# A change to a kernel

A Trainium2 kernel in raw Bass. Each change is traced through the code before it is run; then its result is given, and at the end why.

## The inputs

From the reference program:

~~~python
D_MODEL = 1024
BATCH = 1
SEQ = 256
DEPTH = 1
DEC_BATCH = 1
DEC_SEQ = 1024
PAST_LEN = 128
MIX_WIDTH = D_MODEL
ATTN_WIDTH = MIX_WIDTH // 2
FOURIER_WIDTH = MIX_WIDTH - ATTN_WIDTH
N_ATTN_HEADS = 4
ATTN_HEAD_V = ATTN_WIDTH // N_ATTN_HEADS
ATTN_HEAD_QK = ATTN_HEAD_V // 2
N_FOURIER_GROUPS = 4
FOURIER_GROUP = FOURIER_WIDTH // N_FOURIER_GROUPS
IN_PROJ_WIDTH = 3 * ATTN_WIDTH + FOURIER_WIDTH
Q_BLOCK = 128
PEER_HEADS = 8
PEER_N_KEYS = 128
PEER_N_EXPERTS = PEER_N_KEYS * PEER_N_KEYS
PEER_QUERY_DIM = 128
PEER_HALF = PEER_QUERY_DIM // 2
PEER_TOPK = 16
TOKEN_BLOCK = 128
LN_EPS = 1e-5
RMS_EPS = 1e-5
DEEPNORM_ALPHA = (2 * DEPTH) ** 0.25
DEEPNORM_BETA = (8 * DEPTH) ** -0.25
kernel_name = 'hybrid_diffattn_fnet_peer_encoder'
_drawn_inputs = setup_inputs
def setup_inputs(seed: int = 0) -> dict:
    key = jax.random.key(seed)
    ks = jax.random.split(key, 24)
    f32 = jnp.float32
    def nrm(k, shape, scale):
        return jax.random.normal(k, shape, f32) * scale
    col_scale = jnp.concatenate([jnp.ones((2 * ATTN_WIDTH,), f32),
                                 jnp.full((ATTN_WIDTH + FOURIER_WIDTH,), DEEPNORM_BETA, f32)])
    return {
        'x_prompt': nrm(ks[0], (BATCH, SEQ, D_MODEL), 1.0),
        'x_sample': nrm(ks[1], (DEC_BATCH, DEC_SEQ, D_MODEL), 1.0),
        'ln_in_g': 1.0 + nrm(ks[2], (D_MODEL,), 0.02),
        'ln_in_b': nrm(ks[3], (D_MODEL,), 0.02),
        'w_in': nrm(ks[4], (DEPTH, D_MODEL, IN_PROJ_WIDTH), D_MODEL ** -0.5) * col_scale,
        'lambda_q1': nrm(ks[5], (DEPTH, ATTN_HEAD_QK), 0.1),
        'lambda_k1': nrm(ks[6], (DEPTH, ATTN_HEAD_QK), 0.1),
        'lambda_q2': nrm(ks[7], (DEPTH, ATTN_HEAD_QK), 0.1),
        'lambda_k2': nrm(ks[8], (DEPTH, ATTN_HEAD_QK), 0.1),
        'subln_g': 1.0 + nrm(ks[9], (DEPTH, ATTN_HEAD_V), 0.02),
        'w_fourier': nrm(ks[10], (DEPTH, N_FOURIER_GROUPS, FOURIER_GROUP, FOURIER_GROUP),
                         FOURIER_GROUP ** -0.5 * DEEPNORM_BETA),
        'b_fourier': nrm(ks[11], (DEPTH, N_FOURIER_GROUPS, FOURIER_GROUP), 0.02),
        'w_out': nrm(ks[12], (DEPTH, MIX_WIDTH, D_MODEL), MIX_WIDTH ** -0.5 * DEEPNORM_BETA),
        'ln1_g': 1.0 + nrm(ks[13], (DEPTH, D_MODEL), 0.02),
        'ln1_b': nrm(ks[14], (DEPTH, D_MODEL), 0.02),
        'peer_wq': nrm(ks[15], (DEPTH, D_MODEL, PEER_HEADS * PEER_QUERY_DIM), D_MODEL ** -0.5),
        'peer_subkeys': nrm(ks[16], (DEPTH, PEER_HEADS, 2, PEER_N_KEYS, PEER_HALF), PEER_HALF ** -0.5),
        'peer_u': nrm(ks[17], (DEPTH, PEER_N_EXPERTS, D_MODEL), D_MODEL ** -0.5),
        'peer_v': nrm(ks[18], (DEPTH, PEER_N_EXPERTS, D_MODEL), DEEPNORM_BETA),
        'ln2_g': 1.0 + nrm(ks[19], (DEPTH, D_MODEL), 0.02),
        'ln2_b': nrm(ks[20], (DEPTH, D_MODEL), 0.02),
    }
def setup_inputs(seed=0):
    import zlib
    import numpy as np
    out = dict(_drawn_inputs(seed))
    spreads = {}
    factors = {}
    for name, (base, spread) in spreads.items():
        noise = np.random.default_rng([zlib.crc32(name.encode()), seed]).standard_normal(out[name].shape)
        drawn = base * np.exp(spread * noise) if base else spread * noise
        out[name] = __import__('jax').numpy.asarray(drawn.astype(out[name].dtype))
    for name, factor in factors.items():
        out[name] = (out[name] * factor).astype(out[name].dtype)
    return out
~~~

## The kernel

This version passes the check below. Parts that the changes do not touch are left out, as marked.

~~~python
from collections import namedtuple
from contextlib import ExitStack
import numpy as np
import concourse.bass as bass
from concourse import mybir
F32 = mybir.dt.float32
U32 = mybir.dt.uint32
F32R = mybir.dt.float32r
BF16 = mybir.dt.bfloat16
ALU = mybir.AluOpType
ACT = mybir.ActivationFunctionType
AX = mybir.AxisListType
P = 128
D = 1024
DC = D // P
S_PROMPT, S_SAMPLE = 256, 1024
NT = (S_PROMPT + S_SAMPLE) // P
T = NT * P
H = 4
HF = 4
DQK = 64
PH = 8
NK = 128
TOPK = 16
NSLOT = PH * TOPK
# ... lines 26 to 31 left out
NT_P = S_PROMPT // P
DIST_W = 2 * S_SAMPLE - P
RING = 8
NG_P, NG_S = 2, 3
NG = NG_P + NG_S
# ... lines 37 to 42 left out
assert FILL_BEFORE + ACTS_AT_UNIT * FILL_UNIT == NG_P * 128
ND = NT - NG
TD = ND * P
HN = TD // 2
ROUND = 4
# ... lines 48 to 53 stand in the diff
PIECES, GATES_A, GATES_B = 35, 25, 34
PIECES_AT = [7] * 5 + [0] + [6] * 5 + [5]
HELD_AT = [0, 6]
RING_1 = 5
PHASE_2 = (NH - 1) * 2 * NSLOT
assert NR == HALF_AT[-1] and sum(PIECES_AT) == NH * PIECES and len(PIECES_AT) <= NR
# ... lines 60 to 62 left out
ROWS = [(2, 3)] * (NT - NG)
LOOKED = [*range(NG, NT), NT_P]
SCORED = [*range(NT_P), *HELD, *LOOKED]
assert RING == RING_P and 2 * HN == TD and 2 * NSLOT % RING_P == 0
WIDE_A, NARROW_B = 4, 4
NCAND = WIDE_A * TOPK + (TOPK - WIDE_A) * NARROW_B
assert all(a < WIDE_A or b < NARROW_B for a in range(TOPK) for b in range(TOPK) if (a + 1) * (b + 1) <= TOPK)
NEG = -3.0e38
LAST = [*range(NT_P, NG), *(NG + t for t in (2, 3, 0, 1, 4))]
# ... lines 72 to 74 left out
Scratch = namedtuple("Scratch", "scur cand pick vals idf pabf iab eidf posu pshift pquot iu which")
def token_blocks():
# ... lines 77 to 83 stand in the diff
        def sb(name, at, cols, dt=F32):
            assert origin + 4 * (at + cols) <= nc.sbuf_usable_end
            return nc.alloc_sbuf_tensor_at(name, [P, cols], dt, offset=origin + 4 * at)
        def sem(name):
            return ctx.enter_context(nc.semaphore(name))
        BIG, XLN, QK, WB, GB, SM = 0, 20480, 30720, 40960, 49152, 51200
        big = sb("big", BIG, NT * 2 * D)
        xln = sb("xln", XLN, NT * D)
        qk = sb("qk", QK, DC * T)
        wbuf = sb("wbuf", WB, 8 * D)
        gb = sb("gb", GB, 2 * D)
        ident = sb("ident", SM, P)
        idx_sb = sb("idx_sb", SM + P, NG * P, U32)
        small = sb("small", SM + (NG + 1) * P, 1240)
        ah_sb, al_sb = sb("ah_sb", BIG, 4 * TD, F32R), sb("al_sb", BIG + 4 * TD, 4 * TD, F32R)
        peer_sb = sb("peer_sb", BIG + 8 * TD, 2 * D)
# ... lines 100 to 106 left out
        uh_sb = [sb(f"uh_sb{k}", a, D, F32R) for k, a in enumerate(u_at)]
        ul_sb = [sb(f"ul_sb{k}", a + D, D, F32R) for k, a in enumerate(u_at)]
        u_raw = [sb(f"u_raw{k}", a + D, D) for k, a in enumerate(u_at)]
# ... lines 110 to 116 left out
        xtb = [big[:, 0:2 * D].rearrange("p (c t) -> p c t", c=DC), big[:, 2 * D:10 * D].rearrange("p (c t) -> p c t", c=DC)]
# ... lines 118 to 190 left out
        def lookup_area(take, apart):
            scores = take(2 * PH * NK)
            room = take(PH * NCAND + NSLOT * TOPK // 2) if apart else scores[:, 0:PH * NCAND + NSLOT * TOPK // 2]
            return Scratch(
# ... lines 195 to 199 left out
                pabf=take(NSLOT).bitcast(BF16).rearrange("p (c s) -> p c s", c=2),
                iab=take(2 * NSLOT).rearrange("p (c s) -> p c s", c=2),
                eidf=room[:, 0:NSLOT],
                posu=take(NSLOT).bitcast(U32).rearrange("p (h k) -> p h k", h=PH),
                pshift=take(2 * NSLOT).bitcast(U32).rearrange("p (c s) -> p c s", c=2),
                pquot=take(2 * NSLOT).bitcast(BF16).rearrange("p (c s) -> p c s", c=4),
                iu=take(2 * PH * TOPK).bitcast(U32).rearrange("p (r k) -> p r k", r=2 * PH),
                which=take(TOPK * PH // 2).bitcast(BF16).rearrange("p (a h) -> p a h", a=TOPK))
        pre, look = lookup_area(wk, True), lookup_area(lk, False)
        iab = pre.iab
        hot = big[:, 10 * D:12 * D].rearrange("p (w b n) -> p w b n", w=2, b=8)
        slot_t = wk(3 * P).rearrange("p (w t) -> p w t", w=3)
        xq = wk(3 * NSLOT).bitcast(BF16).rearrange("p (q c s) -> p q c s", q=3, c=2)
# ... lines 213 to 219 stand in the diff
        idx = idx_sb[:, 0:NG * P].rearrange("p (t s) -> p t s", t=NG)
        fixed_p = [big[:, 0:D], big[:, D:2 * D], qk[:, 0:D], qk[:, D:2 * D]]
        ring_trunk = fixed_p + [xn[:, NT - KEPT + k, :] for k in range(KEPT)]
        ring_late = fixed_p + [big[:, (16 + k) * D:(17 + k) * D] for k in range(KEPT)]
        assert len(ring_trunk) == len(ring_late) == RING_P
        def row_p(n):
            return (ring_trunk if n < FILL_TRUNK else ring_late)[n % RING_P]
        act_p, coef_p, gact_p, gates_p = (big[:, 10 * D + 2 * k * NSLOT:10 * D + 2 * (k + 1) * NSLOT]
                                          .rearrange("p (t s) -> p t s", t=NG_P) for k in range(4))
        sum_p = big[:, 11 * D:12 * D]
        spread = [wbuf[:, :].rearrange("p (j t) -> p j t", j=NK), big[:, 0:8 * D].rearrange("p (j t) -> p j t", j=NK)]
        xh = xh_sb[:, :].rearrange("p (c t) -> p c t", c=DC)
        xl = xl_sb[:, :].rearrange("p (c t) -> p c t", c=DC)
        ah = ah_sb[:, :].rearrange("p (e t) -> p e t", e=ROUND)
        al = al_sb[:, :].rearrange("p (e t) -> p e t", e=ROUND)
        uh = [u[:, :].rearrange("p (c i) -> p c i", c=DC) for u in uh_sb]
        ul = [u[:, :].rearrange("p (c i) -> p c i", c=DC) for u in ul_sb]
        vh = vh_sb[:, :].rearrange("p (e d) -> p e d", e=ROUND)
        vl = vl_sb[:, :].rearrange("p (e d) -> p e d", e=ROUND)
        vr = v_raw[:, :].rearrange("p (e d) -> p e d", e=ROUND)
        g_in_two = [gate_sb[:, 0:TD], big[:, 8 * TD + 2 * D:9 * TD + 2 * D]]
        hid = [gate_sb[:, TD:2 * TD], gate_sb[:, 2 * TD:3 * TD]]
        act, coef, gact = (big[:, 9 * TD + 2 * D + k * NSLOT:9 * TD + 2 * D + (k + 1) * NSLOT] for k in range(3))
        assert 9 * TD + 2 * D + 3 * NSLOT <= 8 * D
        ring = [peer_sb[:, 0:D], xn[:, 0, :], xn[:, 1, :]] + [late_sb[:, k * D:(k + 1) * D] for k in range(5)]
# ... lines 245 to 252 stand in the diff
        acc = [twin[2], twin[3], twin[1], twin[0], twin[1]]
        assert len(acc) == ND
        act_psum = [t[:, :].rearrange("p (h n) -> p h n", h=2) for t in twin[:2]]
        def bank(n):
            return twin[n // 2][:, 512 * (n % 2):512 * (n % 2) + 512]
        def score_bank(t, c):
            return bank(4 * t + c if t < NT_P else (6 if t in (*HELD, *LOOKED[:2]) else 2) + c % 2)
        x_in = [sem(f"x_in{t}") for t in range(NT)]
        gain_in = [sem(f"gain_in{k}") for k in range(3)]
# ... lines 262 to 299 left out
        g_mm, g_ev = sem("g_mm"), sem("g_ev")
        g_out = [sem(f"g_out{m}") for m in range(2)]
# ... lines 302 to 307 stand in the diff
        vh_done, vl_done = sem("vh_done"), sem("vl_done")
        h_mm, hid_done = sem("h_mm"), sem("hid_done")
        gated, ah_done, al_done = sem("gated"), sem("ah_done"), sem("al_done")
# ... lines 311 to 317 left out
        merged_p = sem("merged_p")
# ... lines 319 to 322 left out
        y_done, y_out = sem("y_done"), sem("y_out")
        block = ctx.enter_context(nc.Block())
        turns, spent = [], [2 * NG_P * NSLOT // RING_P] * RING
        for n in range(2 * NG_S * NSLOT):
            k = n % (RING_1 if n < PHASE_2 else RING)
# ... lines 328 to 333 stand in the diff
            h = max(k for k in range(2 * NG_S) if HALF_AT[k] <= q)
# ... lines 335 to 341 stand in the diff
            looks = [("look", sum(pieces[:q]) + n) for n in range(pieces[q])]
            if q < HALF_AT[1] and HELD[0] == NT_P:
                return looks + slots
            both = sorted([((k + 0.5) / len(x), x[k]) for x in (slots, looks) for k in range(len(x))])
            return [what for _, what in both]
        def round_of(piece):
            return next(r for r in range(NR) if sum(PIECES_AT[:r + 1]) > piece)
        @block.sync
        def _(sp):
            w_in_v = w_in.rearrange("(c p) n -> p c n", p=P)
            w_out_v = w_out.rearrange("(c p) n -> p c n", p=P)
            wq_v = wq.rearrange("(c p) n -> p c n", p=P)
            def load_consts(b):
                cc, scn, wf, bf = four_c[b]
                sp.dma_start(cc, dft_chan[0]).then_inc(four_in, 16)
                sp.dma_start(scn, dft_chan[1]).then_inc(four_in, 16)
                sp.dma_start(wf, w_f.rearrange("g c e -> c g e")).then_inc(four_in, 16)
                sp.dma_start(bf, b_f.rearrange("g e -> e g"), allow_slow_non_contiguous=True).then_inc(four_in, 16)
            def load_gains(k, g, b):
                sp.dma_start(g_row, g.partition_broadcast(P)).then_inc(gain_in[k], 16)
                sp.dma_start(b_row, b.partition_broadcast(P)).then_inc(gain_in[k], 16)
# ... lines 363 to 372 left out
            for k in range(2):
                sp.dma_start(dft_p[:, k], dft_prompt[k].rearrange("(c p) s -> p c s", p=P)).then_inc(dft_in[k], 16)
            for a, v in enumerate((lq1, lk1, lq2, lk2)):
                sp.dma_start(lam4[:, a, :], v.partition_broadcast(P)).then_inc(lam_in, 16)
            sp.dma_start(sub_g, subln_g.partition_broadcast(P)).then_inc(lam_in, 16)
            sp.dma_start(w_out_p, w_out_v).then_inc(w_out_in, 16)
            sp.dma_start(sk_p, skt.rearrange("c d h n -> (c d) h n")).then_inc(sk_in, 16)
# ... lines 380 to 387 left out
            for k in range(KEPT):
                sp.dma_start(kept[k * P:(k + 1) * P, :], xn[:, NT - KEPT + k, :]).then_inc(kept_out, 16)
# ... lines 390 to 394 left out
            for n in (1, 2):
                for k in range(2):
# ... lines 397 to 400 left out
                    sp.dma_start(w2[:, k], dft_sample[k].rearrange("(c p) s -> p c s", p=P)[
# ... lines 402 to 411 left out
            for k in range(KEPT):
                sp.dma_start(xn[:, NT - KEPT + k, :], kept[k * P:(k + 1) * P, :]).then_inc(x_in[NT - KEPT + k], 16)
            sp.wait_ge(wo_mm, 2 * NT)
            for m in range(8):
                sp.dma_start(w8[:, m], wq_v[:, :, m * P:(m + 1) * P]).then_inc(block_in[m], 16)
# ... lines 417 to 427 stand in the diff
            g_by_i = gates.rearrange("j i t -> i j t")
            for m in range(2):
# ... lines 430 to 433 left out
            with sp.Fori(0, ND - 1) as i:
                for m in range(2):
# ... lines 436 to 445 stand in the diff
                sp.dma_start(g_in_two[c % 2], gates[c]).then_inc(g_in[c % 2], 16)
            def load_v(q, e):
                if q:
                    sp.wait_ge(y_mm, q * NA)
                sp.dma_start(vr[:, e, :], v_by_j[q * ROUND + e]).then_inc(v_in[e], 16)
            def load_held(k):
                if k:
# ... lines 453 to 458 stand in the diff
            store_gates(ND - 1, 1)
            sp.wait_ge(held_out, 16 * NH)
            load_held(0)
            for e in range(ROUND):
                load_v(0, e)
            sp.wait_ge(started, 1)
            load_u(2)
            sp.wait_ge(g_out[1], 16 * (ND + 1))
            for c in range(2):
                load_gates(c)
            for q in range(NR):
                for e in range(ROUND):
# ... lines 471 to 484 stand in the diff
                sp.wait_ge(y_done, NT_P + n + 1)
                sp.dma_start(out[t * P:(t + 1) * P, :], xn[:, t, :]).then_inc(y_out, 16)
            sp.wait_ge(y_out, 16 * NT)
        @block.gpsimd
        def _(pool):
# ... lines 490 to 504 left out
            for n in range(2 * NG_P * NSLOT):
# ... lines 506 to 524 left out
                pool.indirect_dma_start(row_p(n), None, (pu, pv)[v],
                                        bass.IndirectOffsetOnAxis(ap=idx[:, t, c:c + 1], axis=0))\
                    .then_inc(row_in_p[n % RING_P], 16)
            pool.wait_ge(o_norm, NT)
            pool.wait_ge(ot_ev, NT)
# ... lines 530 to 536 stand in the diff
                made[0] += 1
                ins.then_inc(tab_step, 1)
                pool.wait_ge(tab_step, made[0])
# ... lines 540 to 581 left out
            for n in range(2 * NG_S * NSLOT):
                g, v, c = n // (2 * NSLOT), n // NSLOT % 2, n % NSLOT
                k, before = turns[n]
                if v == 0 and c == 0:
                    pool.wait_ge(retrieved, NT - NG_S + g + 1)
# ... lines 587 to 599 left out
        def _(act_e):
            def evac(dst, src, func=ACT.Copy, **kw):
                return nc.scalar.activation(dst, src, func, **kw)
# ... lines 603 to 616 left out
            def take_vf(b):
                t0, nt = BATCHES[b]
                n = 2 * t0
                for m in range(2):
                    for t in range(t0, t0 + nt):
                        act_e.wait_ge(vf_mm, n + 1)
                        evac(vf[:, t, 512 * m:512 * m + 512], bank(n % 8)).then_inc(vf_ev, 1)
                        n += 1
            def take_fourier(b, blocks):
                bf, trig, zt = four_c[b][3], trigb[b], ztb[b]
                act_e.wait_ge(four_in, 64 * (b + 1))
                for n in blocks:
                    w, tok = (S_PROMPT, 0) if b == 0 else (512, 512 * (n - 1))
                    for j in range(2 * HF):
# ... lines 631 to 633 left out
                        evac(trig[:, j // HF, j % HF, 0:w], bank(j % 4)[:, 0:w]).then_inc(dft_ev, 1)
                    for g in range(HF):
# ... lines 636 to 639 left out
                        evac(zt[:, m % 2, 0:w], bank(4 + m % 2)[:, 0:w]).then_inc(z_ev, 1)
# ... lines 641 to 643 left out
            def take_output(v):
# ... lines 645 to 650 left out
                evac(vf[:, tq, 512 + h * P:512 + (h + 1) * P], o, scale=rinv[:, v % 2, 0:1]).then_inc(o_ev, 1)
            def attend(of):
                mine = [u for u, (_, b, _) in enumerate(units) if b == of]
                for u in mine:
# ... lines 655 to 669 left out
                    if u == mine[0] + ACTS_AT_UNIT:
                        act_e.wait_ge(acts_p, 1)
                        evac(gact_p, act_p, ACT.Gelu_apprx_tanh).then_inc(gacts_p, 1)
# ... lines 673 to 696 left out
            def load_scores(t, turn):
                if t:
                    act_e.wait_ge(sc_used, turn)
                for c in range(4):
                    act_e.wait_ge(sc_mm, 4 * place_of(t) + c + 1)
                    last = evac(pre.scur.rearrange("p r n -> p (r n)")[:, 512 * c:512 * c + 512], score_bank(t, c))
                    last.then_inc(sc_ev, 1)
                act_e.wait_ge(sc_ev, 4 * place_of(t) + 4)
                act_e.sem_inc(sc_cur, 1)
            def hold_scores(t):
                for c in range(4):
                    act_e.wait_ge(sc_mm, 4 * place_of(t) + c + 1)
                    evac(staged[t - HELD[0]][:, 512 * c:512 * c + 512], score_bank(t, c)).then_inc(sc_ev, 1)
            def gate_exps(turn):
                act_e.wait_ge(best_sub, turn + 1)
                flat = best.rearrange("p h k -> p (h k)")
                nc.scalar.activation(flat, flat, ACT.Exp).then_inc(gate_exp, 1)
# ... lines 714 to 729 left out
            for n in range(8, 24):
                m, a = divmod(n - 8, 2)
                take_qk(1, m, 512 * a, 512, n)
                if n == 8 + 3:
                    load_scores(1, 1)
                if n == 8 + 5:
                    gate_exps(0)
            gate_exps(1)
# ... lines 738 to 743 left out
            act_e.wait_ge(wo_mm, 2 * NT)
            for k in range(1, len(QUERY_BLOCKS)):
# ... lines 746 to 755 stand in the diff
                act_e.wait_ge(dist_mm, i * NB + b + 1)
                act_e.wait_ge(g_mm, i * NB + b + 1)
                nc.scalar.activation(hot[:, 1, 4 * (b % 2):4 * (b % 2) + GB_T, :].rearrange("p k n -> p (k n)"),
                                     bank(4 + b % 2), ACT.Relu, bias=iota_row[:, 1:2], scale=-1.0).then_inc(hot_j, 1)
            def hot_i_rows(i, b):
# ... lines 761 to 763 left out
                for k in range(at, GB_T):
                    t = GB_T * b + k
                    c = (k - at) * NK
                    last = nc.scalar.activation(hot[:, 0, 4 * (b % 2) + k, :], bank(b % 2)[:, c:c + NK], ACT.Relu,
# ... lines 768 to 776 left out
            def spread_tile(i, left):
# ... lines 778 to 782 left out
                evac(slot_t[:, 2, :], bank(0)[:, P:2 * P]).then_inc(turn_ev, 1)
                act_e.wait_ge(turn_ev, i + 1)
                for b in range(NB + 2):
                    if left > 1 and b == LOAD_AT:
                        load_scores(LOOKED[i + 2], NT_P + i + 2)
                    if left > 0 and b == EXP_AT:
                        gate_exps(NT_P + i + 1)
# ... lines 790 to 796 left out
            act_e.sem_inc(hid_done, 2)
# ... lines 798 to 800 left out
            for n in range(2 * ND):
                t, half = divmod(n, 2)
# ... lines 803 to 811 stand in the diff
            def load_x(g):
                evac(xcur, xn[:, NG_P + g, :]).then_inc(x_cur, 1)
# ... lines 814 to 820 stand in the diff
                         act_psum[c % 2][:, :, 0:HN], ACT.Gelu_apprx_tanh).then_inc(hid_done, 1)
                def gated_hi(e):
                    c = q * ROUND + e
                    act_e.wait_ge(gated, c + 1)
                    if q and e == 0:
# ... lines 826 to 833 stand in the diff
                    load_x(0)
                gated_hi(0)
                next_u(3)
                v_hi(q, 0)
                gelu(1)
                v_hi(q, 1)
                gated_hi(1)
                v_hi(q, 2)
                gelu(2)
                v_hi(q, 3)
                gated_hi(2)
                next_u(4)
                gelu(3)
                gated_hi(3)
                next_u(5)
                next_u(6)
                for k in range(NH):
                    if q == round_of(k * PIECES + GATES_A):
                        gate_exps(NT - NH + k)
                for g in range(NG_S):
                    if q == HALF_AT[2 * g + 1] - 1:
                        act_e.wait_ge(acts, g + 1)
                        evac(gact, act, ACT.Gelu_apprx_tanh).then_inc(gacts, 1)
                    if g and q == HALF_AT[2 * g] - 1:
                        act_e.wait_ge(merged, g)
                        load_x(g)
# ... lines 860 to 868 left out
        def _(pe):
# ... lines 870 to 936 left out
            def att_scores(u, first):
                h, b, qt = units[u]
                w_all = BATCHES[b][1] * P
                for c in range(2):
                    if not first:
                        pe.wait_ge(biased, 2 * (u - 1) + c + 1)
                    rows = slice(c * DQK, (c + 1) * DQK)
# ... lines 944 to 967 left out
            def attend(of):
                mine = [u for u, (_, b, _) in enumerate(units) if b == of]
# ... lines 970 to 996 left out
            def scores_of(t):
                b = int(t >= NT_P)
                a = t - BATCHES[b][0]
                for n in range(4):
                    c, h4 = divmod(n, 2)
                    if b:
                        pe.wait_ge(sc_ev, 4 * place_of(t) + n - 1)
                    rows = slice(c * DQK, (c + 1) * DQK)
                    for j in range(4):
                        h = 4 * h4 + j
                        last = nc.tensor.matmul(score_bank(t, n)[:, j * NK:(j + 1) * NK],
                                                qkb[b][rows, h, a * P:(a + 1) * P], skb[b][rows, h, :],
                                                start=True, stop=True)
                    last.then_inc(sc_mm, 1)
# ... lines 1011 to 1049 left out
            for t in range(NT_P):
                scores_of(t)
# ... lines 1052 to 1059 left out
            attend(1)
            project_out(1, wfull)
# ... lines 1062 to 1070 stand in the diff
                r, g = divmod(b, 8)
                at = ROWS[i][1]
                last = nc.tensor.matmul(bank(4 + b % 2), stack[:, r, 1, :], tab[:, g, :, :].rearrange("p k n -> p (k n)"),
                                        start=True, stop=True)
                if at < GB_T:
                    last = nc.tensor.matmul(bank(b % 2)[:, 0:(GB_T - at) * NK], stack[:, r, 0, :],
                                            tab[:, g, at:GB_T, :].rearrange("p k n -> p (k n)"), start=True, stop=True)
                last.then_inc(dist_mm, 1)
            for i in range(ND):
                pe.wait_ge(retrieved, NT_P + i + 1)
                if i:
                    pe.wait_ge(sc_ev, 4 * place_of(LOOKED[i + 1]) + 4)
# ... lines 1083 to 1094 left out
                for b in range(NB):
# ... lines 1096 to 1108 left out
                    if b == SCORES_AT and i + 2 < len(LOOKED):
                        scores_of(LOOKED[i + 2])
            for n in range(2 * ND):
# ... lines 1112 to 1116 left out
                for c in range(4):
                    j = 4 * half + c
                    last = nc.tensor.transpose(bank(n % 8)[:, c * P:(c + 1) * P], xn[:, NG + t, j * P:(j + 1) * P],
# ... lines 1120 to 1130 stand in the diff
                    for lhs, rhs in ((uh, xh), (uh, xl), (ul, xh)):
                        for h in range(2):
                            last = nc.tensor.matmul(
                                act_psum[e % 2][:, h, 0:HN], lhs[k_u][:, k, :], rhs[:, k, h * HN:(h + 1) * HN],
                                start=(k == 0 and rhs is xh and lhs is uh), stop=(k == DC - 1 and lhs is ul))
                last.then_inc(h_mm, 1)
            def sums(q, first, final):
                def part(t, e):
                    toks = slice(t * P, (t + 1) * P)
                    begins = e == 0 and (t >= WHOLE or first)
                    ends = e == ROUND - 1 and (t >= WHOLE or final)
# ... lines 1142 to 1147 left out
                def ready(e):
                    pe.wait_ge(ah_done, q * ROUND + (e + 1))
                    pe.wait_ge(al_done, q * ROUND + (e + 1))
                    pe.wait_ge(vh_done, q * ROUND + (e + 1))
                    pe.wait_ge(vl_done, q * ROUND + (e + 1))
                for t in range(WHOLE):
                    for e in range(ROUND - 1):
# ... lines 1155 to 1161 stand in the diff
                            ready(e)
                        last = part(t, e)
                    last.then_inc(y_mm, 1)
                for t in range(WHOLE):
                    last = part(t, ROUND - 1)
                    if final:
                        last.then_inc(y_mm, 1)
                pe.wait_ge(y_add, q * NA + (ND + 1))
# ... lines 1170 to 1183 stand in the diff
            def link(ins):
                done[0] += 1
# ... lines 1186 to 1191 left out
            def ln_apply(which, t0, t1, ready, k, gains, rows=(g_row, b_row)):
# ... lines 1193 to 1195 left out
                dve.wait_ge(gain_in[k], gains)
                for t in range(t0, t1):
                    r = xn[:, t, :]
                    link(nc.vector.scalar_tensor_tensor(out=r, in0=r, scalar=mv[:, t, 0:1], in1=rows[0],
# ... lines 1200 to 1207 left out
            def attend(of, between):
# ... lines 1209 to 1214 left out
                mine = [u for u, (_, b, _) in enumerate(units) if b == of]
                for u in mine:
# ... lines 1217 to 1219 left out
                    first = w - P - qt * P
# ... lines 1221 to 1237 left out
                dve.wait_ge(o_ev, 2 * (mine[-1] + 1))
# ... lines 1239 to 1265 left out
            def fill(count):
                for n in range(filled[0], min(filled[0] + count, 2 * NG_P * NSLOT)):
# ... lines 1268 to 1273 left out
                    else:
# ... lines 1275 to 1284 left out
                        if c == NSLOT - 1:
                            for m in (n - 1, n):
                                dve.wait_ge(row_used_p[m % RING_P], m // RING_P + 1)
                            nc.vector.tensor_tensor(y, y, sum_p, ALU.add).then_inc(merged_p, 1)
                            dve.wait_ge(merged_p, t + 1)
# ... lines 1290 to 1294 left out
            def prompt_coefs():
# ... lines 1296 to 1299 left out
                dve.wait_ge(coefs_p, 1 + NG_P)
# ... lines 1301 to 1329 left out
            def restart():
                dve.wait_ge(chain, steps[0])
                dve.sem_clear(chain)
                steps[0] = 0
            def u_lo(c):
                k = c % U_SLOTS
                dve.wait_ge(uh_done, c + 1)
                nc.vector.tensor_tensor(ul_sb[k][:, :], u_raw[k][:, :], uh_sb[k][:, :].bitcast(F32), ALU.subtract)\
                    .then_inc(ul_done, 1)
            def v_lo(q, e):
                dve.wait_ge(vh_done, q * ROUND + e + 1)
                nc.vector.tensor_tensor(vl[:, e, :], vr[:, e, :], vh[:, e, :].bitcast(F32), ALU.subtract)\
                    .then_inc(vl_done, 1)
            def retrieval(turn, w, tile, options):
# ... lines 1344 to 1359 left out
                def rows(r, k):
# ... lines 1361 to 1397 left out
                def lookup(c, part):
# ... lines 1399 to 1406 left out
                    elif part == 1:
                        rows = w.idf.rearrange("p (c a h) -> p c a h", c=2, a=TOPK)[:, c, :, :]
# ... lines 1409 to 1437 left out
                def gates_b():
# ... lines 1439 to 1443 left out
                    else:
                        dst = gates_p[:, tile, :] if tile < NG_P else gates_g[:, tile - NG_P, :]
# ... lines 1446 to 1448 left out
                out_p = [lambda r=r, k=k: rows(r, k) for r in range(0, 2 * PH, 2) for k in range(2)] + [sums]
# ... lines 1450 to 1452 left out
            for t in range(NT_P):
                for n, piece in enumerate(retrieval(t, pre, t, 3)):
                    piece()
                    if t and n < FILL_BESIDE:
                        fill(1)
                restart()
            fill(FILL_BEFORE - filled[0])
            attend(1, fill_unit)
# ... lines 1461 to 1472 stand in the diff
                    t = GB_T * b + k
                    last = nc.vector.tensor_scalar(hot[:, 0, 4 * (b % 2) + k, :], iota_row, slot_t[:, 0, t:t + 1],
                                                   slot_t[:, 2, t:t + 1], ALU.is_equal, ALU.mult)
                last.then_inc(hot_v, 1)
            def spread_unit(i, pieces):
                dve.wait_ge(turn_ev, i + 1)
                for b in range(NB):
                    hot_rows(i, b, ROWS[0])
                    for piece in pieces[(b * len(pieces) + NB - 1) // NB:((b + 1) * len(pieces) + NB - 1) // NB]:
                        piece()
                restart()
            with dve.Fori(0, ND - 1) as i:
                spread_unit(i, retrieval(i + (NT_P + 1), pre, None, 5))
            spread_unit(ND - 1, retrieval(NT_P + ND, pre, NT_P, 5))
            for n in range(2 * ND):
                t, half = divmod(n, 2)
                cols = slice(t * P, (t + 1) * P)
                rows = slice(4 * half, 4 * half + 4)
                dve.wait_ge(xh_ev, n + 1)
                nc.vector.tensor_tensor(xl[:, rows, cols], bank(n % 8).rearrange("p (c t) -> p c t", c=4),
                                        xh[:, rows, cols].bitcast(F32), ALU.subtract).then_inc(xl_ev, 1)
# ... lines 1494 to 1503 left out
            def slot(n):
# ... lines 1505 to 1520 left out
            def merge(g):
                for n in (2 * NSLOT * (g + 1) - 2, 2 * NSLOT * (g + 1) - 1):
                    slot_done(n)
                y = xn[:, NG_P + g, :]
                nc.vector.tensor_tensor(y, y, xcur, ALU.add).then_inc(merged, 1)
            def coefficients(g):
                for n in range(2 * NSLOT * g + NSLOT - RING, 2 * NSLOT * g + NSLOT):
                    slot_done(n)
                dve.sem_inc(acts, 1)
                dve.wait_ge(gacts, g + 1)
                nc.vector.tensor_tensor(coef, gact, gates_g[:, g, :], ALU.mult).then_inc(coefs, 1)
# ... lines 1532 to 1538 stand in the diff
                dve.wait_ge(ah_done, c + 1)
                e = c % ROUND
                nc.vector.tensor_tensor(al[:, e, :], hid[c % 2], ah[:, e, :].bitcast(F32), ALU.subtract)\
                    .then_inc(al_done, 1)
            def add(q, k):
                t = WHOLE + k
                dve.wait_ge(y_mm, q * NA + k + 1 + (WHOLE if q == NR - 1 and t == ND - 1 else 0))
                dve.wait_ge(y_add, q * NA + ND + k)
                nc.vector.tensor_tensor(xn[:, NG + t, :], xn[:, NG + t, :], acc[t][:, :], ALU.add).then_inc(y_add, 1)
            def add_whole(t):
                dve.wait_ge(y_mm, (NR - 1) * NA + NA - 1 + t + 1)
                nc.vector.tensor_tensor(xn[:, NG + t, :], xn[:, NG + t, :], acc[t][:, :], ALU.add)\
# ... lines 1551 to 1556 left out
            def item(what, n):
                if what == "slot":
                    slot(n)
                else:
                    looks[n]()
                    if n % PIECES == PIECES - 1:
                        restart()
            def peer_round(q):
                for g in range(NG_S):
                    if q == HALF_AT[2 * g]:
                        dve.wait_ge(x_cur, g + 1)
                    if q == HALF_AT[2 * g + 1]:
                        coefficients(g)
                todo = items_of(q)
                for what in DVE_ORDER.split():
                    if what == "p":
                        if q:
                            add(q - 1, NA - 1)
                    elif what[0] == "g":
                        gated_part(q * ROUND + int(what[1]))
# ... lines 1577 to 1584 stand in the diff
                        add(q, int(what[1]))
                    elif what == "n":
                        if q == NR - 1:
                            last_part(0)
                    elif what == "m":
                        if q == NR - 1:
                            last_rows(0)
                    else:
                        for _ in range(len(todo) if what == "*" else min(1, len(todo))):
                            item(*todo.pop(0))
                assert not todo
                for g in range(NG_S):
                    if q == HALF_AT[2 * g + 2] - 1:
                        merge(g)
            def last_part(n):
                a, b = LAST_PARTS[n]
                own = slice(NT_P + a, NT_P + b)
                for p in range(a, b):
# ... lines 1603 to 1607 left out
                    else:
# ... lines 1609 to 1611 left out
                        dve.wait_ge(y_add, (NR - 1) * NA + ND + k + 1)
# ... lines 1613 to 1616 left out
            def last_rows(n):
# ... lines 1618 to 1621 left out
                dve.wait_ge(gain_in[2], 64)
                for p in range(a, b):
# ... lines 1624 to 1626 left out
                    nc.vector.scalar_tensor_tensor(out=r, in0=r, scalar=rstd[:, NT_P + p:NT_P + p + 1], in1=gains_s[1],
                                                   op0=ALU.mult, op1=ALU.add).then_inc(y_done, 1)
# ... lines 1629 to 1636 left out
def kernel(**inputs):
# ... lines 1638 to 1642 left out
    arrays = {
# ... lines 1644 to 1647 left out
        "ln1_g": f["ln1_g"][0], "ln1_b": f["ln1_b"][0], "wq": f["peer_wq"][0],
        "skt": _np.ascontiguousarray(f["peer_subkeys"][0].transpose(1, 3, 0, 2)).reshape(2, DQK, PH, NK),
        "pu": f["peer_u"][0],
        "ut": f["peer_u"][0].reshape(P, NK, DC, P).transpose(1, 3, 2, 0).reshape(NK, P, D),
        "pv": f["peer_v"][0], "ln2_g": f["ln2_g"][0], "ln2_b": f["ln2_b"][0],
        "dft_sample": _np.stack(dft_tables(S_SAMPLE, (S_SAMPLE * P) ** -0.5)).astype(_np.float32),
        "dft_prompt": _np.stack(dft_tables(S_PROMPT, (S_PROMPT * P) ** -0.5)).astype(_np.float32),
        "dft_chan": _np.stack([c, -s]).astype(_np.float32),
    }
    nc = _bacc.Bacc("TRN2", target_bir_lowering=False, num_devices=1)
    args, feed = [], {}
    for name, a in arrays.items():
        feed[f"in_{name}"] = _np.ascontiguousarray(a)
        args.append(nc.dram_tensor(f"in_{name}", a.shape, F32, kind="ExternalInput").ap())
# ... lines 1662 to 1667 stand in the diff
    y = r.results[0]["out_y"]
    return y[None, :S_PROMPT], y[None, S_PROMPT:]
~~~

## The check

Each version is built for the chip and then run in the instruction-level simulator with its race detector on. The run must end, and the outputs must be finite and agree with the reference within bounds. A version can fail by a data race, a semaphore race, a deadlock, NaN or inf, wrong values, a read of memory that it has not written, or a refusal by the build. The simulator fills memory that was never written with NaN and refuses most reads of bytes that still belong to an earlier tile.

## Change 1, to the kernel above

~~~diff
--- before.py
+++ after.py
@@ -48,6 +48,9 @@
 NR = NK // ROUND
 WHOLE = 2
 U_SLOTS = 3
+AHEAD = [ROUND * q + ROUND - 1 for q in range(1, NR, 2)][-16:]
+COMPUTED = [c for c in range(NK) if c not in AHEAD]
+AHEAD_SLOTS, EXP_AHEAD, GAINS_AHEAD = 3, len(AHEAD) - 3, len(AHEAD) - 6
 NH = 2
 HELD = range(NG - NH, NG)
 HALF_AT = [0, 6, 12, 17, 22, 27, 32]
@@ -77,7 +80,7 @@
     return [(a, min(a + 512, T)) for a in range(0, T, 512)]
 QUERY_BLOCKS = [(a, a + 2) for a in range(0, NT, 2)]
 def build(nc, x, ln_g, ln_b, w_in, lq1, lk1, lq2, lk2, subln_g, w_f, b_f, w_out, ln1_g, ln1_b,
-          wq, skt, pu, ut, pv, ln2_g, ln2_b, dft_sample, dft_prompt, dft_chan, gates, kept, held, out):
+          wq, skt, pu, ut, pv, ln2_g, ln2_b, dft_sample, dft_prompt, dft_chan, gates, kept, held, hidden, out):
     ctx = ExitStack()
     with ctx:
         origin = (nc.sbuf_base + 31) // 32 * 32
@@ -213,7 +216,7 @@
         sq = pre.pquot[:, 0:2, :]
         stack = wk(4 * NSLOT).bitcast(BF16).rearrange("p (r c s) -> p r c s", r=4, c=2)
         ident_h = wk(P // 2).bitcast(BF16)
-        tab = big[:, 8 * D:10 * D].bitcast(BF16).rearrange("p (g k n) -> p g k n", g=8, k=4)
+        tab = qk[:, 0:2 * D].bitcast(BF16).rearrange("p (g k n) -> p g k n", g=8, k=4)
         hot_flat = hot.rearrange("p w b n -> p (w b n)")
         val, digit1, digit0 = (hot_flat[:, k * NK:(k + 1) * NK] for k in range(3))
         pick32 = hot_flat[:, 3 * NK:3 * NK + 32]
@@ -245,8 +248,12 @@
         assert len(ring) == RING
         xcur = peer_sb[:, D:2 * D]
         gates_g = gb[:, 2 * D - NG_S * NSLOT:2 * D].rearrange("p (t s) -> p t s", t=NG_S)
-        staged = [big[:, a * D:(a + 2) * D] for a in (2, 4)]
-        gains_p = (big[:, 8 * D:9 * D], big[:, 9 * D:10 * D])
+        staged = [wbuf[:, a * D:(a + 2) * D] for a in (0, 2)]
+        u_ahead = [wbuf[:, (4 + k) * D:(5 + k) * D].rearrange("p (c i) -> p c i", c=DC) for k in range(AHEAD_SLOTS)]
+        x_ahead = xtb[1][:, :, (NG - NT_P) * P:]
+        hid_ahead = [gb[:, D:D + TD], wbuf[:, 7 * D:7 * D + TD]]
+        assert D + TD <= 2 * D - NG_S * NSLOT
+        gains_p = (big[:, 0:D], big[:, D:2 * D])
         gains_s = (big[:, 18 * D:19 * D], big[:, 19 * D:20 * D])
         twin = [ctx.enter_context(nc.psum_tensor(f"twin{b}", [P, 1024], F32)) for b in range(4)]
         wide = twin[2:]
@@ -302,6 +309,9 @@
         xh_mm, xh_ev, xl_ev = sem("xh_mm"), sem("xh_ev"), sem("xl_ev")
         u_in = [sem(f"u_in{k}") for k in range(U_SLOTS)]
         v_in = [sem(f"v_in{e}") for e in range(ROUND)]
+        ua_in = [sem(f"ua_in{k}") for k in range(AHEAD_SLOTS)]
+        ahead_mm, ahead_ev, ahead_in = sem("ahead_mm"), sem("ahead_ev"), sem("ahead_in")
+        ahead_out = [sem(f"ahead_out{k}") for k in range(2)]
         held_out, held_in = sem("held_out"), sem("held_in")
         g_in = [sem(f"g_in{e}") for e in range(2)]
         uh_done, ul_done = sem("uh_done"), sem("ul_done")
@@ -328,6 +338,8 @@
             turns.append((k, spent[k]))
             spent[k] += 1
         NA = ND - WHOLE
+        def nth(c):
+            return sum(1 for k in COMPUTED if k < c)
         def place_of(t):
             return SCORED.index(t)
         def items_of(q):
@@ -335,7 +347,7 @@
             mine = range(HALF_AT[h], HALF_AT[h + 1])
             pieces = [PIECES_AT[r] if r < len(PIECES_AT) else 0 for r in range(NR)]
             total = NSLOT + sum(pieces[r] for r in mine)
-            share = [2 if r < NR - 1 else 1 for r in mine]
+            share = [(7, 6)[r % 2] if r < NR - 1 else 3 for r in mine]
             ends = [total * sum(share[:r + 1 - mine[0]]) // sum(share) - sum(pieces[mine[0]:r + 1]) for r in mine]
             first = ends[q - mine[0] - 1] if q > mine[0] else 0
             slots = [("slot", h * NSLOT + n) for n in range(first, ends[q - mine[0]])]
@@ -417,11 +429,25 @@
             sp.wait_ge(x1_done, NT)
             sp.dma_start(skb[1], skt.rearrange("c d h n -> (c d) h n")).then_inc(sk_in, 16)
             sp.wait_ge(wq_mm, 8 * len(QUERY_BLOCKS))
-            for rows, v in zip(gains_p, (ln2_g, ln2_b)):
-                sp.dma_start(rows, v.partition_broadcast(P)).then_inc(gain_in[2], 16)
+            def load_ahead(k):
+                if k >= AHEAD_SLOTS:
+                    sp.wait_ge(ahead_mm, k - AHEAD_SLOTS + 1)
+                sp.dma_start(u_ahead[k % AHEAD_SLOTS].rearrange("p c i -> p (c i)"), ut[AHEAD[k]])\
+                    .then_inc(ua_in[k % AHEAD_SLOTS], 16)
+            for k in range(AHEAD_SLOTS):
+                load_ahead(k)
             for k, t in enumerate(HELD):
                 sp.wait_ge(sc_ev, 4 * place_of(t) + 4)
                 sp.dma_start(held[k], staged[k]).then_inc(held_out, 16)
+            for k in range(len(AHEAD)):
+                if k == GAINS_AHEAD:
+                    sp.wait_ge(merged_p, NG_P)
+                    for rows, v in zip(gains_p, (ln2_g, ln2_b)):
+                        sp.dma_start(rows, v.partition_broadcast(P)).then_inc(gain_in[2], 16)
+                if k + AHEAD_SLOTS < len(AHEAD):
+                    load_ahead(k + AHEAD_SLOTS)
+                sp.wait_ge(ahead_ev, k + 1)
+                sp.dma_start(hidden[k], hid_ahead[k % 2]).then_inc(ahead_out[k % 2], 16)
             for t in range(NT_P):
                 sp.wait_ge(y_done, t + 1)
                 sp.dma_start(out[t * P:(t + 1) * P, :], xn[:, t, :]).then_inc(y_out, 16)
@@ -436,10 +462,13 @@
                     store_gates(i, m)
             store_gates(ND - 1, 0)
             v_by_j = pv.rearrange("(i j) d -> j i d", j=NK)
-            def load_u(c):
-                if c >= U_SLOTS:
-                    sp.wait_ge(h_mm, c - U_SLOTS + 1)
-                sp.dma_start(u_raw[c % U_SLOTS][:, :], ut[c]).then_inc(u_in[c % U_SLOTS], 16)
+            def load_u(n):
+                if n >= U_SLOTS:
+                    sp.wait_ge(h_mm, n - U_SLOTS + 1)
+                sp.dma_start(u_raw[n % U_SLOTS][:, :], ut[COMPUTED[n]]).then_inc(u_in[n % U_SLOTS], 16)
+            def load_hidden(c):
+                sp.wait_ge(al_done, c - 1)
+                sp.dma_start(hid[c % 2], hidden[AHEAD.index(c)]).then_inc(ahead_in, 16)
             def load_gates(c):
                 if c >= 2:
                     sp.wait_ge(gated, c - 1)
@@ -453,6 +482,8 @@
                     sp.wait_ge(retrieved, NT - NH + k)
                 sp.dma_start(look.scur.rearrange("p r n -> p (r n)"), held[k]).then_inc(held_in, 16)
             sp.wait_ge(g_out[0], 16 * (ND + 1))
+            for k in range(2):
+                sp.wait_ge(ahead_out[k], 8 * len(AHEAD))
             load_u(0)
             sp.wait_ge(sc_ev, 4 * NT)
             load_u(1)
@@ -471,14 +502,17 @@
                     if q:
                         load_v(q, e)
                 for k in range(ROUND):
-                    if q * ROUND + k + 3 < NK:
-                        load_u(q * ROUND + k + 3)
-                    if q * ROUND + k + 2 < NK:
-                        load_gates(q * ROUND + k + 2)
+                    c = q * ROUND + k
+                    if c in COMPUTED and nth(c) + U_SLOTS < len(COMPUTED):
+                        load_u(nth(c) + U_SLOTS)
+                    if c + 2 < NK:
+                        load_gates(c + 2)
+                    if c + 2 in AHEAD:
+                        load_hidden(c + 2)
                 for n in range(1, NH):
                     if q == HELD_AT[n] - 1:
                         load_held(n)
-            sp.wait_ge(h_mm, NK - 2)
+            sp.wait_ge(h_mm, len(COMPUTED) - 1)
             for rows, v in zip(gains_s, (ln2_g, ln2_b)):
                 sp.dma_start(rows, v.partition_broadcast(P)).then_inc(gain_in[2], 16)
             for n, t in enumerate(LAST):
@@ -530,7 +564,6 @@
             pool.wait_ge(merged_p, NG_P)
             options(pre.which)
             pool.wait_ge(iota_done, 5)
-            pool.wait_ge(y_done, NT_P)
             pool.wait_ge(wq_mm, 8 * len(QUERY_BLOCKS))
             made = [0]
             def then(ins):
@@ -746,10 +779,19 @@
                 take_queries(k)
             for t in HELD:
                 hold_scores(t)
+            load_scores(LOOKED[0], NT_P)
+            for k in range(len(AHEAD)):
+                if k == EXP_AHEAD:
+                    gate_exps(NT_P)
+                act_e.wait_ge(ahead_mm, k + 1)
+                if k >= 2:
+                    act_e.wait_ge(ahead_out[k % 2], 16 * (k // 2))
+                evac(hid_ahead[k % 2].rearrange("p (h t) -> p h t", h=2), act_psum[k % 2][:, :, 0:HN],
+                     ACT.Gelu_apprx_tanh).then_inc(ahead_ev, 1)
+            load_scores(LOOKED[1], NT_P + 1)
             take_std(4, 0, NT_P)
-            load_scores(LOOKED[0], NT_P)
-            load_scores(LOOKED[1], NT_P + 1)
-            gate_exps(NT_P)
+            for k in range(2):
+                act_e.wait_ge(ahead_out[k], 8 * len(AHEAD))
             act_e.wait_ge(held_out, 16 * NH)
             act_e.wait_ge(y_done, NT_P)
             def hot_j_rows(i, b):
@@ -803,9 +845,9 @@
                 act_e.wait_ge(xh_mm, n + 1)
                 evac(xh[:, 4 * half:4 * half + 4, t * P:(t + 1) * P],
                      bank(n % 8).rearrange("p (c t) -> p c t", c=4)).then_inc(xh_ev, 1)
-            def u_hi(c):
-                act_e.wait_ge(u_in[c % U_SLOTS], 16 * (c // U_SLOTS + 1))
-                evac(uh_sb[c % U_SLOTS][:, :], u_raw[c % U_SLOTS][:, :]).then_inc(uh_done, 1)
+            def u_hi(n):
+                act_e.wait_ge(u_in[n % U_SLOTS], 16 * (n // U_SLOTS + 1))
+                evac(uh_sb[n % U_SLOTS][:, :], u_raw[n % U_SLOTS][:, :]).then_inc(uh_done, 1)
             def v_hi(q, e):
                 act_e.wait_ge(v_in[e], 16 * (q + 1))
                 evac(vh[:, e, :], vr[:, e, :]).then_inc(vh_done, 1)
@@ -814,7 +856,9 @@
             def peer_round(q):
                 def gelu(e):
                     c = q * ROUND + e
-                    act_e.wait_ge(h_mm, c + 1)
+                    if c in AHEAD:
+                        return
+                    act_e.wait_ge(h_mm, nth(c) + 1)
                     if c >= 2:
                         act_e.wait_ge(al_done, c - 1)
                     evac(hid[c % 2].rearrange("p (h t) -> p h t", h=2),
@@ -826,8 +870,9 @@
                         act_e.wait_ge(y_mm, q * NA)
                     evac(ah[:, e, :], hid[c % 2]).then_inc(ah_done, 1)
                 def next_u(k):
-                    if q * ROUND + k < NK:
-                        u_hi(q * ROUND + k)
+                    c = q * ROUND + k - U_SLOTS
+                    if c in COMPUTED and nth(c) + U_SLOTS < len(COMPUTED):
+                        u_hi(nth(c) + U_SLOTS)
                 gelu(0)
                 if q == 0:
                     act_e.wait_ge(g_out[1], 16 * (ND + 1))
@@ -1062,9 +1107,20 @@
             for k in range(1, len(QUERY_BLOCKS)):
                 project_queries(k, w8)
             pe.wait_ge(sk_in, 32)
-            for t in (*HELD, *LOOKED[:2]):
+            for t in (*HELD, LOOKED[0]):
                 scores_of(t)
+            for k in range(len(AHEAD)):
+                pe.wait_ge(ua_in[k % AHEAD_SLOTS], 16 * (k // AHEAD_SLOTS + 1))
+                if k >= 2:
+                    pe.wait_ge(ahead_ev, k - 1)
+                for c in range(DC):
+                    for h in range(2):
+                        last = nc.tensor.matmul(act_psum[k % 2][:, h, 0:HN], u_ahead[k % AHEAD_SLOTS][:, c, :],
+                                                x_ahead[:, c, h * HN:(h + 1) * HN], start=(c == 0), stop=(c == DC - 1))
+                last.then_inc(ahead_mm, 1)
+            scores_of(LOOKED[1])
             pe.wait_ge(sc_ev, 4 * place_of(LOOKED[1]) + 4)
+            pe.wait_ge(ahead_ev, len(AHEAD))
             pe.sem_inc(g_mm, 2)
             pe.wait_ge(tab_done, 32)
             def distances(i, b):
@@ -1120,11 +1176,13 @@
                                                ident[:, :])
                 last.then_inc(xh_mm, 1)
             pe.wait_ge(xl_ev, 2 * ND)
-            def activations(q, slot, e):
-                c, k_u = q * ROUND + e, (slot * ROUND + e) % U_SLOTS
-                pe.wait_ge(uh_done, c + 1)
-                pe.wait_ge(ul_done, c + 1)
-                pe.wait_ge(hid_done, c + 1)
+            def activations(q, e):
+                c, n = q * ROUND + e, nth(q * ROUND + e)
+                k_u = n % U_SLOTS
+                pe.wait_ge(uh_done, n + 1)
+                pe.wait_ge(ul_done, n + 1)
+                if c >= 2:
+                    pe.wait_ge(hid_done, nth(c - 1) + 2)
                 if e < 2:
                     pe.wait_ge(y_add, q * NA + (ND - 1 + e))
                 for k in range(DC):
@@ -1155,7 +1213,7 @@
                         if t == 0:
                             ready(e)
                         part(t, e)
-                pe.wait_ge(hid_done, q * ROUND + (ROUND + 2))
+                pe.wait_ge(hid_done, nth(q * ROUND + ROUND) + 2)
                 for t in range(WHOLE, ND - 1):
                     for e in range(ROUND):
                         if t == WHOLE and e == ROUND - 1:
@@ -1170,14 +1228,15 @@
                 for e in range(ROUND):
                     last = part(ND - 1, e)
                 last.then_inc(y_mm, 1)
-            def peer_round(q, slot, first=False, final=False):
+            def peer_round(q, first=False, final=False):
                 for e in range(ROUND):
-                    activations(q, slot, e)
+                    if q * ROUND + e in COMPUTED:
+                        activations(q, e)
                 sums(q, first, final)
-            peer_round(0, 0, first=True)
+            peer_round(0, first=True)
             for q in range(1, NR - 1):
-                peer_round(q, q)
-            peer_round(NR - 1, NR - 1, final=True)
+                peer_round(q)
+            peer_round(NR - 1, final=True)
         @block.vector
         def _(dve):
             done = [0]
@@ -1461,12 +1520,12 @@
             assert filled[0] == FILL_TRUNK
             add_mix(1, lambda n: fill(FILL_HALF))
             fill(2 * NG_P * NSLOT)
+            for piece in retrieval(NT_P, pre, None, 5):
+                piece()
+            restart()
             for t in range(NT_P):
                 ln_stats(t)
             ln_apply(4, 0, NT_P, y_done, 2, 32, gains_p)
-            for piece in retrieval(NT_P, pre, None, 5):
-                piece()
-            restart()
             def hot_rows(i, b, rows):
                 dve.wait_ge(g_mm, i * NB + b + 1)
                 for k in range(*rows):
@@ -1532,7 +1591,10 @@
                 nc.vector.tensor_scalar(xn[:, NG_P + g, :], xcur, ALPHA, None, ALU.mult).then_inc(coefs, 1)
                 dve.wait_ge(coefs, g * 2 + 2)
             def gated_part(c):
-                dve.wait_ge(hid_done, c + 3)
+                if c in AHEAD:
+                    dve.wait_ge(ahead_in, 16 * (AHEAD.index(c) + 1))
+                else:
+                    dve.wait_ge(hid_done, nth(c) + 3)
                 dve.wait_ge(g_in[c % 2], 16 * (c // 2 + 1))
                 nc.vector.tensor_tensor(hid[c % 2], hid[c % 2], g_in_two[c % 2], ALU.mult).then_inc(gated, 1)
             def lo_part(c):
@@ -1577,8 +1639,9 @@
                     elif what[0] == "l":
                         lo_part(q * ROUND + int(what[1]))
                     elif what[0] == "u":
-                        if q * ROUND + int(what[1]) < NK:
-                            u_lo(q * ROUND + int(what[1]))
+                        c = q * ROUND + int(what[1]) - U_SLOTS
+                        if c in COMPUTED and nth(c) + U_SLOTS < len(COMPUTED):
+                            u_lo(nth(c) + U_SLOTS)
                     elif what[0] == "v":
                         v_lo(q, int(what[1]))
                     elif what[0] == "a":
@@ -1662,6 +1725,7 @@
     args.append(nc.dram_tensor("spread_gates", (NK, P, TD), F32, kind="Internal").ap())
     args.append(nc.dram_tensor("kept_rows", (KEPT * P, D), F32, kind="Internal").ap())
     args.append(nc.dram_tensor("held_scores", (NH, P, 2 * PH * NK), F32, kind="Internal").ap())
+    args.append(nc.dram_tensor("hidden_ahead", (len(AHEAD), P, TD), F32, kind="Internal").ap())
     args.append(nc.dram_tensor("out_y", (T, D), F32, kind="ExternalOutput").ap())
     build(nc, *args)
     r = _run(nc, [feed], core_ids=[0])
~~~

### Trace

1. Hunks in order.
- Constants: AHEAD, COMPUTED, AHEAD_SLOTS=3, EXP_AHEAD, GAINS_AHEAD.
- `build` gains a DRAM argument `hidden`.
- `tab` moves from big[8D:10D] to qk[0:2D].
- `staged` moves to wbuf[0:4D]; `u_ahead` is wbuf[4D:7D]; `x_ahead` is a view of xtb[1]; `hid_ahead` is gb[D:D+TD] and wbuf[7D:7D+TD]; `gains_p` moves to big[0:2D].
- New semaphores ua_in, ahead_mm, ahead_ev, ahead_in, ahead_out.
- `nth`, and new weights in `share`.
- SP: load_ahead, stores of `hidden`, load_u by rank, load_hidden, final h_mm count.
- Pool: the y_done wait is removed.
- ACT: ahead loop; load_scores, gate_exps and take_std reordered; u_hi and gelu by rank.
- PE: ahead matmuls in twin[0:2]; activations by rank.
- DVE: retrieval(NT_P) before the prompt norm; gated_part and the u tokens by rank.
- `kernel`: DRAM tensor of (16, P, TD).

2. Constants. NR=32, so q=1,3,..,31 gives AHEAD = 7,15,..,127, 16 entries. COMPUTED has 112. EXP_AHEAD=13, GAINS_AHEAD=10. TD=640, HN=320. `D + TD` = 1664 and 2D-3*128 = 1664, so the assert holds with equality and gates_g is untouched.

3. Does `x_ahead` have the right shape? xtb[1] is big[2D:10D] as (8, 1024); the offset is (5-2)*128=384, leaving 640 columns, tiles 5..9, the ND tiles. Each matmul writes 320 fp32, 1280 bytes, inside one bank. Both operands are F32. The lines that fill xtb[1] are left out; the name and the loads that formerly waited for wq_mm before overwriting it fit a layer-normed transpose used by the queries. Writers that formerly hit it, `staged`, `gains_p` and `tab`, all moved away. act_p and hot start at 10D, sum_p at 11D; ring_late starts at 16D. spread[1], big[0:8D], is written by ACT only after the ahead loop, whose evacs each waited on ahead_mm. So x_ahead is intact.

4. wbuf. w8 fills all of it; load_ahead follows `sp.wait_ge(wq_mm, 8 * len(QUERY_BLOCKS))`. ACT writes `staged` after sc_mm, which PE raises after the query matmuls, and PE matmuls complete in program order by the Trainium skill's TensorE page. Before spread[0] overwrites wbuf, ACT waits ahead_out 128 on both and held_out 32. gb[D:] held the ln1 rows; their last reader precedes x1_done, on which the queries depend. Closed.

5. Ahead ring. Load 3 waits ahead_mm 1; PE at k=3 waits ua_in[0] 32; load 15 waits ahead_mm 13. PE k=2 waits ahead_ev 1, k=15 waits 14. ACT k=2 waits ahead_out[0] 16, k=15 waits ahead_out[1] 112 after seven stores. Store k+2 cannot be issued before store k landed, because ACT's evac k+2 waits for it; no count mixes two transfers. The total per semaphore is 8*16=128. Banks 0-3: scores_of(5), n=3, waits sc_ev 18, which ACT reaches after take_queries and hold_scores in its FIFO, so older query evacs have left. Scores stay in banks 6, 7. Spread starts after `pe.wait_ge(ahead_ev, len(AHEAD))`.

6. Can the prologue deadlock? ACT does load_scores(5) (sc_used 2 is old), then evacs k=0..12, then gate_exps(2) waits best_sub 3. DVE reaches that after the fills and sc_cur, which ACT already raised. SP blocks at k=10 on merged_p 2, raised by DVE fills fed by Pool, neither needing SP's later work. Then load_scores(6,3) needs sc_used 3 from that same retrieval and PE's scores_of(6), after PE's ahead loop, which only needs ACT and SP. DVE's norm then needs take_std, issued next by ACT, and gain_in[2] 32, issued at k=10. No cycle.

7. gains_p at big[0:2D] collides with prompt ring rows 0 and 1 (`fixed_p`). The load waits merged_p NG_P. The merge waits rows n-1 and n; these look like the ends of two accumulating chains in y and sum_p, though the middle lines are left out. spread[1] overwrites the gains only after ACT's `act_e.wait_ge(y_done, NT_P)`.

8. tab in qk[0:2D]: Pool's `merged_p` wait precedes the build, so ring rows 2 and 3 are finished. The removed y_done wait guarded tab against gains_p in the old place; the two are disjoint now. qkb[1] must lie outside qk[0:2D], since query evacs ran beside the ring. Can anything overwrite tab while distances still read it? load_u(0) and load_u(1) go before the last store. u_at is left out; load_u(0) waits for g_out[0], the wait that wbuf would need, and load_u(1) for all scores, as the sample queries would need. Neither points at qk[0:2D]. Gathers start with ring[0] in big[5D:6D], which needs the spread stored. The point stays open only on unseen addresses.

9. DVE reorder: retrieval, then restart (chain cleared, steps 0), then the norm through `link` with its own count `done`, then Fori. The loop still starts with steps 0.

10. Rounds by rank. COMPUTED[7]=8. Round 1, e=0..2 are ranks 4,5,6; e=3 (c=7) is skipped by PE, ACT gelu and the u tokens. next_u(3): c=4, u_hi(7); next_u(6): c=7, nothing. Load 7 is issued at c=4 and waits h_mm 5, freeing rank 4's slot. The last rank 111 is loaded at rank 108. The initial three loads are 0,1,2 as before. So every rank is loaded, split and consumed once.

11. hid_done. Initially +2. activations(9) waits nth(8)+2=9, meaning gelus 0..6 finished; twin[1]'s previous hidden user was c=5. gated_part(8) waits nth(8)+3=10, gelu 8 done. For c<2 the wait is gone: in round 0 `pe.wait_ge(xl_ev, 2 * ND)` clears the banks, later y_add does. sums waits nth(8)+2=9 in round 1, all gelus so far, before acc overwrites twin[1].

12. load_hidden(7) runs at c=5 and waits al_done 6: lo_part(5) finished reading hid[1], as gelu(7) formerly required. gelu(9) waits al_done 8. The transfer for 15 waits al_done 14, beyond gated(7)'s ahead_in wait, so one semaphore suffices. Its DRAM source landed: SP waits ahead_out 128 on both before load_u(0). The last one, 127, waits al_done 126. SP blocking there holds back load_u for rank 9, gates 8 and the loads behind them, needed after c=5. No cycle.

13. gains_s: formerly h_mm 126 left slots 0 and 1 busy, so only slot 2 could be reused. Now h_mm 111 leaves rank 111, slot 0; rank 110 in slot 2 is done. Safe.

14. `share`: h=0, total 163, weights 7,6,7,6,7,6 sum 39, ends 22,40,62,80,102,128; h=1 ends 23,42,65,84,107,128; the last half 6,7,6,7,3 ends at 128. Monotone, piece counts per round unchanged, so the gate_exps rounds hold.

15. Weighing: no fault is certain or shown. The riskiest access is tab in qk[0:2D] beside the late loads, closed at its start by `pool.wait_ge(merged_p, NG_P)` and resting at its end on the unseen u_at; next is x_ahead, covered by ACT's ahead_mm waits. The forecast is a pass, with a data race as the residual risk.

Verdict before the run: it passes the check (chance of passing: 77 in 100).

### Result

The version passed the check.

## Why change 1 passed

A near version failed with a semaphore race:

~~~text
SemaphoreRace: Activation (I-8869) waits for semaphore $207 ahead_out >= 16, which can be met by SP (I-189) (incremented it to 16) and also by SP (I-193) (incremented it to 32): on hardware the wait may pass after either.
~~~

From that version to this one:

~~~diff
--- before.py
+++ after.py
@@ -311,5 +311,6 @@
         v_in = [sem(f"v_in{e}") for e in range(ROUND)]
         ua_in = [sem(f"ua_in{k}") for k in range(AHEAD_SLOTS)]
-        ahead_mm, ahead_ev, ahead_out, ahead_in = sem("ahead_mm"), sem("ahead_ev"), sem("ahead_out"), sem("ahead_in")
+        ahead_mm, ahead_ev, ahead_in = sem("ahead_mm"), sem("ahead_ev"), sem("ahead_in")
+        ahead_out = [sem(f"ahead_out{k}") for k in range(2)]
         held_out, held_in = sem("held_out"), sem("held_in")
         g_in = [sem(f"g_in{e}") for e in range(2)]
@@ -447,5 +448,5 @@
                     load_ahead(k + AHEAD_SLOTS)
                 sp.wait_ge(ahead_ev, k + 1)
-                sp.dma_start(hidden[k], hid_ahead[k % 2]).then_inc(ahead_out, 16)
+                sp.dma_start(hidden[k], hid_ahead[k % 2]).then_inc(ahead_out[k % 2], 16)
             for t in range(NT_P):
                 sp.wait_ge(y_done, t + 1)
@@ -482,5 +483,6 @@
                 sp.dma_start(look.scur.rearrange("p r n -> p (r n)"), held[k]).then_inc(held_in, 16)
             sp.wait_ge(g_out[0], 16 * (ND + 1))
-            sp.wait_ge(ahead_out, 16 * len(AHEAD))
+            for k in range(2):
+                sp.wait_ge(ahead_out[k], 8 * len(AHEAD))
             load_u(0)
             sp.wait_ge(sc_ev, 4 * NT)
@@ -784,10 +786,11 @@
                 act_e.wait_ge(ahead_mm, k + 1)
                 if k >= 2:
-                    act_e.wait_ge(ahead_out, 16 * (k - 1))
+                    act_e.wait_ge(ahead_out[k % 2], 16 * (k // 2))
                 evac(hid_ahead[k % 2].rearrange("p (h t) -> p h t", h=2), act_psum[k % 2][:, :, 0:HN],
                      ACT.Gelu_apprx_tanh).then_inc(ahead_ev, 1)
             load_scores(LOOKED[1], NT_P + 1)
             take_std(4, 0, NT_P)
-            act_e.wait_ge(ahead_out, 16 * len(AHEAD))
+            for k in range(2):
+                act_e.wait_ge(ahead_out[k], 8 * len(AHEAD))
             act_e.wait_ge(held_out, 16 * NH)
             act_e.wait_ge(y_done, NT_P)
~~~

The easiest place to break was the two-slot store ring `hid_ahead`. ACT may refill slot k % 2 only after the store of k-2 has left it, while the store of k-1 may still be in flight.

The near version counted both stores on one `ahead_out`. ACT's first such wait, at k=2, asked for 16. SP could already have issued the second store, because `sp.wait_ge(ahead_ev, k + 1)` for k=1 does not depend on ACT's wait. The message says that this wait "can be met by SP (I-189) (incremented it to 16) and also by SP (I-193) (incremented it to 32)". I-189 and I-193 are likely the stores of k=0 and k=1. The Trainium skill's DMA page gives the chip's rule: two DMAs in flight on one semaphore can fill the count before the first has landed, so each in-flight slot needs its own.

The passing version has `.then_inc(ahead_out[k % 2], 16)` and `act_e.wait_ge(ahead_out[k % 2], 16 * (k // 2))`. Store k+2 waits for `ahead_ev` k+3, which ACT raises only after store k has landed, so one semaphore never has two stores in flight. The last wait per slot asks for 112 at k=14 and k=15. The closing waits ask for 8*16 = 128 on each semaphore before `hidden` is read back and before the spread reuses `wbuf`.

The trace in hindsight. Step 5 decided it: it found that "no count mixes two transfers", which is exactly what the near version lacked. Its counts hold: 16 at k=2, 112 at k=15, 128 on each semaphore.

Step 13 is true: "rank 110 in slot 2 is done". `sp.wait_ge(h_mm, len(COMPUTED) - 1)` waits for 111, which covers ranks 0 to 110; 110 % 3 = 2 is right, and rank 111 is 111 % 3 = 0, so the step's facts stand.

Steps 3, 4, 7 and 8 leaned on left-out lines: the writer of `x_ahead`, the last reader of the ln1 rows, the prompt ring's middle, and `u_at`. The pass settles these for the simulator only, including the open doubt over `tab`; a chip run is not run.

To carry over. When a change adds a multi-slot DMA ring whose slots are refilled while another slot's transfer is in flight, check that each increment which a wait does not count is ordered after that wait or after the increments it counts. It is enough that each slot has its own completion semaphore and that its next transfer cannot be issued before the previous one was waited for.
